# A change to a kernel

A Trainium2 kernel in raw Bass. Each change is traced through the code before it is run; then its result is given, and at the end why.

## The inputs

From the reference program:

~~~python
D_MODEL = 1024
BATCH = 1
SEQ = 512
DEPTH = 2
DEC_BATCH = 8
DEC_SEQ = 8
PAST_LEN = 512
PAGE_SIZE = 128
N_MIXERS = 2
N_NSA_LAYERS = (DEPTH + 1) // 2
N_GDN_LAYERS = DEPTH // 2
NSA_HEAD_DIM = 64
NSA_HEADS = D_MODEL // NSA_HEAD_DIM
NSA_KV_GROUPS = 4
NSA_Q_WIDTH = NSA_HEADS * NSA_HEAD_DIM
NSA_KV_WIDTH = NSA_KV_GROUPS * NSA_HEAD_DIM
NSA_N_KV = 6
NSA_CACHED = 4
NSA_IN = NSA_Q_WIDTH + NSA_N_KV * NSA_KV_WIDTH + 3 * NSA_HEADS
CMP_BLOCK = 32
CMP_STRIDE = 16
SEL_BLOCK = 64
SEL_TOP_N = 8
WINDOW = 512
NSA_Q_BLOCK = 64
FORCE_BONUS = 1e4
REL_BUCKETS = 32
REL_MAX_DIST = 128
GDN_HEAD_K = 128
GDN_HEAD_V = 128
GDN_QK_HEADS = D_MODEL // GDN_HEAD_K
GDN_V_HEADS = 2 * GDN_QK_HEADS
GDN_QK_W = GDN_QK_HEADS * GDN_HEAD_K
GDN_V_W = GDN_V_HEADS * GDN_HEAD_V
GDN_CONV = 4
GDN_CONV_CH = 2 * GDN_QK_W + GDN_V_W
GDN_IN = GDN_CONV_CH + GDN_V_W + 2 * GDN_V_HEADS
GDN_CHUNK = 64
FFN_HIDDEN = 4 * D_MODEL
RMS_EPS = 1e-6
NEG_INF = -1e30
~~~

The reference program's inputs, by name, type and shape:

~~~text
x_prompt: float32 [1, 512, 1024]
x_sample: float32 [8, 8, 1024]
cache_kv: float32 [1, 40, 128, 4, 4, 64]
cache_win: float32 [1, 8, 512, 2, 4, 64]
state_ssm: float32 [1, 8, 16, 128, 128]
state_conv: float32 [1, 8, 3, 4096]
page_table: int32 [8, 4]
rel_bias: float32 [32, 16]
norm_mix: float32 [2, 1024]
norm_ffn: float32 [2, 1024]
norm_final: float32 [1024]
nsa_w_in: float32 [1, 1024, 2608]
nsa_w_out: float32 [1, 1024, 1024]
nsa_cmp_w1: float32 [1, 2, 32, 64, 64]
nsa_cmp_w2: float32 [1, 2, 64, 64]
nsa_cmp_pe: float32 [1, 2, 32, 64]
gdn_w_in: float32 [1, 1024, 6176]
gdn_conv_w: float32 [1, 4, 4096]
gdn_a_log: float32 [1, 16]
gdn_dt_bias: float32 [1, 16]
gdn_norm_w: float32 [1, 128]
gdn_w_out: float32 [1, 2048, 1024]
ffn_w1: float32 [2, 1024, 4096]
ffn_w2: float32 [2, 4096, 1024]
~~~

## The kernel

This version passes the check below. Parts that the changes do not touch are left out, as marked.

~~~python
from contextlib import ExitStack
import numpy as np
import concourse.bass as bass
from concourse import mybir
F32 = mybir.dt.float32
I32 = mybir.dt.int32
ALU = mybir.AluOpType
ACT = mybir.ActivationFunctionType
AX = mybir.AxisListType.X
D = 1024
KD = D // 128
TP = 512
NSEQ, TD = 8, 8
TS = NSEQ * TD
T = TP + TS
# ... lines 16 to 24 left out
EPS = 1e-6
FF = 4 * D
GH, GV = 8, 16
SLOTS = 4
HT = T // 2
# ... lines 30 to 84 left out
def release_semaphores(S, keep=()):
    kept = S.dense[keep].semaphores() if keep else []
    gone = [s for s in S.held if not any(s is k for k in kept)]
    S.nc.clear_and_free_semaphores(gone)
    S.nc.all_engine_barrier()
    S.held = kept
class Dense:
    def __init__(self, S, name, weights, kslots):
        self.weights = S.dram[weights]
        self.kslots, self.groups = kslots, self.weights.shape[0] // kslots
        self.prefetched = False
        self.units = kslots * self.groups
        self.loaded = [S.sem(f"{name}_w{i}_loaded") for i in range(SLOTS)]
        self.product = S.sem(f"{name}_product")
        self.bank_free = S.sem(f"{name}_bank_free")
        self.wait_step = S.sem(f"{name}_sp_step")
# ... lines 101 to 104 left out
class DenseStages(dict):
    def __init__(self, S, kslots):
        self.S, self.kslots = S, kslots
# ... lines 108 to 113 left out
def dense_prefetch(sp, S, nxt, prev=None):
# ... lines 115 to 119 left out
    nxt.prefetched = True
# ... lines 121 to 144 left out
def dense_products(pe, S, d, moving, scaled=None):
# ... lines 146 to 182 left out
def dense_chunks(eng, S, d, emit, after=None, ready=None):
# ... lines 184 to 206 left out
class Norm:
    def __init__(self, S, name, index):
        self.index = index
        self.squared = S.sem(f"{name}_squared")
        self.summed = S.sem(f"{name}_summed")
        self.mean = S.sem(f"{name}_mean")
        self.root = S.sem(f"{name}_root")
        self.scaled = S.sem(f"{name}_scaled")
def norm_scalar(act, S, n):
    for k in range(KD):
        S.nc.scalar.activation(S.xn[:, k], S.x[:, k], ACT.Square).then_inc(n.squared, 1)
    act.wait_ge(n.mean, 1)
    S.nc.scalar.activation(S.rstd[:, 0], S.rstd[:, 1], ACT.Sqrt).then_inc(n.root, 1)
def norm_tensor(pe, S, n):
    for k in range(KD):
        pe.wait_ge(n.squared, k + 1)
        for half in range(2):
            mm = S.nc.tensor.matmul(S.pairs[:, 0, half, :], S.ones[:], S.xn[:, k, half * HT:half * HT + HT],
                                    start=k == 0, stop=k == KD - 1)
    mm.then_inc(n.summed, 1)
def norm_vector(dve, S, n):
    v = S.nc.vector
    dve.wait_ge(n.summed, 1)
    v.tensor_scalar(S.rstd[:, 1].rearrange("p (h t) -> p h t", h=2), S.pairs[:, 0], 1.0 / D, EPS, ALU.mult, ALU.add).then_inc(n.mean, 1)
    dve.wait_ge(n.root, 1)
    v.reciprocal(S.rstd[:, 1], S.rstd[:, 0]).then_inc(n.mean, 1)
    dve.wait_ge(n.mean, 2)
    for k in range(KD):
        v.scalar_tensor_tensor(out=S.xn[:, k], in0=S.x[:, k], scalar=S.normw[:, n.index * KD + k:n.index * KD + k + 1],
                               in1=S.rstd[:, 1], op0=ALU.mult, op1=ALU.mult).then_inc(n.scaled, 1)
# ... lines 237 to 248 left out
        S.pages_in = S.sem("pages_in")
        n = Norm(S, "norm0", 0)
        block = ctx.enter_context(nc.Block())
        @block.sync
        def _(sp):
            sp.dma_start(S.x[:], S.dram["x"]).then_inc(x_in, 16)
            sp.wait_ge(table_set, 1)
            sp.dma_start(table[0:BUCKETS, :], S.dram["rel_bias"]).then_inc(loaded, 16)
            sp.dma_start(line_sel[:], S.dram["line_sel"]).then_inc(loaded, 16)
            sp.dma_start(S.cst[:], S.dram["cst"]).then_inc(loaded, 16)
            sp.dma_start(S.normw[:], S.dram["normw"]).then_inc(loaded, 16)
            sp.dma_start(S.gatew[:], S.dram["gate_w"]).then_inc(loaded, 16)
            sp.dma_start(S.pages[:], S.dram["pages"]).then_inc(S.pages_in, 16)
            sp.wait_ge(line_sb, 2)
            sp.dma_start(S.line_dram[:], line[:]).then_inc(line_out, 16)
            sp.wait_ge(line_out, 16)
            a = S.line_dram[0:1, :]
            sp.dma_start(toep_rev[:].rearrange("p (h x) -> p h x", h=H),
                         bass.AP(a.tensor, DMAX - 255, [[1, 128], [LREV, H], [1, 256]])).then_inc(rev_in, 16)
            for h in range(H):
                sp.dma_start(rows_rev[8 * h:8 * h + 8, :],
                             bass.AP(a.tensor, LREV * h, [[1, TD], [1, PAST + TD]])).then_inc(rev_in, 16)
            dense_prefetch(sp, S, S.dense["nsa_in"])
            sp.wait_ge(loaded, 80)
        @block.scalar
        def _(act):
            act.wait_ge(x_in, 16)
            norm_scalar(act, S, n)
        @block.gpsimd
        def _(pool):
            nc.gpsimd.memset(S.eps[:], EPS).then_inc(eps_set, 1)
            nc.gpsimd.memset(S.ones[:], 1.0).then_inc(ones_set, 1)
            pool.wait_ge(ones_set, 1)
            pool.wait_ge(eps_set, 1)
            nc.gpsimd.memset(table[:], 0.0).then_inc(ones_set, 1)
            pool.wait_ge(ones_set, 2)
            nc.gpsimd.memset(table[BUCKETS:BUCKETS + 1, :], NEG).then_inc(table_set, 1)
        @block.tensor
        def _(pe):
            pe.wait_ge(loaded, 80)
            pe.wait_ge(table_set, 1)
            nc.tensor.matmul(S.ps[0:16, 0, :], table[:], line_sel[:, 0:512], start=True, stop=True)
            nc.tensor.matmul(S.ps[0:16, 1, 0:LREV - 512], table[:], line_sel[:, 512:LREV], start=True,
                             stop=True).then_inc(line_mm, 1)
            pe.wait_ge(line_sb, 2)
            norm_tensor(pe, S, n)
            pe.wait_ge(n.mean, 1)
            pe.wait_ge(rev_in, 16 * (H + 1))
            for b in range(8):
                nc.tensor.matmul(S.ps[:, b, :], S.c("flip"), toep_rev[:, 512 * b:512 * b + 512], start=True,
                                 stop=True).then_inc(flip_mm, 1)
            pe.wait_ge(flip_free, 2)
            nc.tensor.matmul(S.ps[:, 0, :], S.c("flip8"), rows_rev[:, 0:512], start=True, stop=True)
            nc.tensor.matmul(S.ps[:, 1, 0:TD], S.c("flip8"), rows_rev[:, 512:512 + TD], start=True,
                             stop=True).then_inc(flip_mm, 1)
        @block.vector
        def _(dve):
            dve.wait_ge(line_mm, 1)
            nc.vector.tensor_copy(line[:, 0:512], S.ps[0:16, 0, :]).then_inc(line_sb, 1)
            nc.vector.tensor_copy(line[:, 512:LREV], S.ps[0:16, 1, 0:LREV - 512]).then_inc(line_sb, 1)
            dve.wait_ge(loaded, 80)
            dve.wait_ge(x_in, 16)
            norm_vector(dve, S, n)
            for b in range(8):
                dve.wait_ge(flip_mm, b + 1)
                nc.vector.tensor_copy(S.toep[:, 2 * b:2 * b + 2, :].rearrange("p a b -> p (a b)"),
                                      S.ps[:, b, :]).then_inc(flip_free, 1)
            dve.wait_ge(flip_mm, 9)
            nc.vector.tensor_copy(S.rowb[:, 0:512], S.ps[:, 0, :]).then_inc(flip_free, 1)
            nc.vector.tensor_copy(S.rowb[:, 512:520], S.ps[:, 1, 0:TD]).then_inc(flip_free, 1)
            dve.wait_ge(flip_free, 10)
def nsa_in_stage(S):
    nc = S.nc
    NS = NSEQ + 1
    STR = PAST // CST
# ... lines 324 to 326 left out
    sem = S.sem
    gate_mm, gate_act, gate_turned, gates_done = sem("gate_mm"), sem("gate_act"), sem("gate_turned"), sem("gates_done")
    gates_out, gates_back = sem("gates_out"), sem("gates_back")
    kv_out, copied = sem("kv_out"), sem("win_copied")
# ... lines 331 to 333 left out
    late = [sem(f"cmp_pages3_{q}") for q in ("sp", "pool")]
    prompt_in, product, bias_set = sem("cmp_prompt_in"), sem("cmp_product"), sem("cmp_bias_set")
    other_half, added, silu_done = sem("cmp_other_half"), sem("cmp_added"), sem("cmp_silu_done")
    second_mm, stored = sem("cmp_second_mm"), sem("cmp_stored")
    with ExitStack() as ctx:
# ... lines 339 to 342 left out
        shifted, total = sb("cmp_shifted", [128, NS * STR + 8]), sb("cmp_total", [128, NS * STR + 8])
# ... lines 344 to 348 left out
        columns = lambda u: NS * STR + (8 if u in (0, 2) else 0)
# ... lines 350 to 358 left out
        block = ctx.enter_context(nc.Block())
# ... lines 360 to 384 left out
        def _(pool):
            pool.dma_start(S.out["win_old"], S.dram["win_rows"][:, TD:, :]).then_inc(copied, 16)
            pool.wait_ge(S.pages_in, 16)
            for u in (0, 2, 1):
                if u == 1:
                    pool.wait_ge(x_out, 16)
                with pool.Fori(0, NSEQ) as n:
                    for j in range(NPG):
                        page = pool.value_load(S.pages[0:1, bass.ds(n * NPG + j, 1)], min_val=0, max_val=S.npool - 1)
                        pool.dma_start(pages(u)[:, bass.ds(n * NPG + j, 1)],
                                       S.dram["cache_cmp"][u, bass.ds(page, 1)].rearrange("a p t -> p a t")
                                       ).then_inc(early[u], 16)
            pool.wait_ge(product, 2)
            late_pages(pool, 1)
# ... lines 399 to 537 left out
def prompt_attention_stage(S):
    nc = S.nc
    NJ = PT * 4
    with ExitStack() as ctx:
# ... lines 542 to 556 left out
        sem = S.sem
        vt_mm, vt_out, consts, neg_set = sem("pa_vt_mm"), sem("pa_vt_out"), sem("pa_consts"), sem("pa_neg_set")
        score, biased, maxed, exped = sem("pa_score"), sem("pa_biased"), sem("pa_maxed"), sem("pa_exped")
        fac_step, fac_set, scaled = sem("pa_fac_step"), sem("pa_fac_set"), sem("pa_scaled")
# ... lines 561 to 564 left out
        S.kv_in = [sem(f"da_kv_in{b}") for b in range(KV_BUFFERS)]
        block = ctx.enter_context(nc.Block())
# ... lines 567 to 604 left out
        def _(sp):
            kv_load(sp, S, 0)
        @block.gpsimd
        def _(pool):
            nc.gpsimd.memset(csc[:], 0.0).then_inc(consts, 1)
            for job in range(NJ):
                pool.wait_ge(fac_set, job + 1)
                for half in range(2):
                    for i in range(PT - 1):
                        p = prob[job % 3][half][:, p_at(i):p_at(i) + width(i)]
                        nc.gpsimd.tensor_scalar(p, p, fac[:, job % 2, half, i:i + 1], None, ALU.mult).then_inc(scaled, 1)
# ... lines 616 to 753 left out
        def _(dve):
# ... lines 755 to 760 left out
            def bias_max(job, i):
# ... lines 762 to 765 left out
                for half in range(2):
                    dve.wait_ge(score, 2 * k + half + 1)
                    tail = S.ps[:, score_bank(k, half), n - w:n]
# ... lines 769 to 865 left out
def decode_attention_stage(S):
# ... lines 867 to 870 left out
    with ExitStack() as ctx:
        sb = lambda name, shape: ctx.enter_context(nc.sbuf_tensor(name, shape, F32))
        sem = S.sem
# ... lines 874 to 893 left out
        score, tail, sel_set, cached, maxed, prob = (
# ... lines 895 to 898 left out
        block = ctx.enter_context(nc.Block())
        out_d = S.dense["nsa_out"]
        @block.sync
        def _(sp):
            for n in range(1, NSEQ):
                if n >= KV_BUFFERS:
                    sp.wait_ge(pv, last[n - KV_BUFFERS] + 1)
                kv_load(sp, S, n)
            sp.wait_ge(pv, last[4] + 1)
            sp.dma_start(S.x[:].rearrange("p k t -> p (k t)"), S.x_dram[:]).then_inc(x_back, 16)
            for n, slots in ((5, (2, 3)), (6, (0, 1))):
                sp.wait_ge(pv, last[n] + 1)
                for u in slots:
                    sp.dma_start(S.ring[:, u], out_d.weights[u]).then_inc(out_d.loaded[u], 16)
            out_d.prefetched = True
            sp.wait_ge(x_back, 16)
# ... lines 915 to 984 left out
                nc.tensor.transpose(S.ps[0:TS, TN, 0:128], sc[w % 3][:, PAST:PAST + TS], S.c("ident")).then_inc(turned, 1)
# ... lines 986 to 1004 left out
                nc.tensor.transpose(S.ps[:, XB, 0:128], o2[:].rearrange("p a d -> p (a d)"), S.c("ident")).then_inc(o_turned, 1)
# ... lines 1006 to 1039 left out
        def _(act):
# ... lines 1041 to 1052 left out
            def copies(w):
# ... lines 1054 to 1056 left out
                a_.activation(pt[:, w % 2, :], S.ps[:, TB + w % 2, :], ACT.Copy).then_inc(turned_out, 1)
                a_.activation(ptn[:, w % 2, :], S.ps[0:TS, TN, 0:128], ACT.Copy).then_inc(turned_out, 1)
            def out_copy(n):
                act.wait_ge(o_turned, n + 1)
                for half in range(2):
                    p = slice(64 * half, 64 * half + 64)
                    a_.activation(
                        S.xn[p, :, n * TD + TP:n * TD + TP + TD].rearrange("p (k h) t -> p k h t", k=2),
                        S.ps[p, XB, 0:128].rearrange("p (k g h t) -> p k g h t", k=2, g=2, h=4)[:, :, half], ACT.Copy).then_inc(o_out, 1)
            exp(0)
            act.wait_ge(ct_mm, 1)
            for h in range(2):
                a_.activation(cprobt[:, 4 * h:4 * h + 4, :].rearrange("p n r -> p (n r)"), S.ps[0:NC, TB + h, :],
                              ACT.Copy).then_inc(ct_out, 1)
# ... lines 1071 to 1080 left out
        def _(dve):
# ... lines 1082 to 1087 left out
            def scores(w):
# ... lines 1089 to 1098 left out
                dve.wait_ge(tail, w + 1)
# ... lines 1100 to 1102 left out
            def combine(n):
                bank = S.ps[:, OB + n % 2, :]
                dve.wait_ge(pv, last[n] + 1)
                v.reciprocal(fac[:], rsum[:, n % 2, :]).then_inc(comb_step, 1)
# ... lines 1107 to 1163 left out
STEP = {p: i + 1 for i, p in enumerate(PRODUCTS)}
BANK = {1: 0, 2: 0, 6: 1, 7: 1, 5: 2, 3: 2, 4: 3}
OPENS = (1, 5, 6, 4)
class Seven:
    def __init__(self, S, name):
        self.weights = S.dram["w_" + name]
        self.units = self.weights.shape[0]
        self.prefetched = False
        self.loaded = [S.sem(f"{name}_w{i}_loaded") for i in range(SLOTS)]
        self.product = S.sem(f"{name}_product")
    def semaphores(self):
        return [*self.loaded, self.product]
class Block7:
    def __init__(self, kind, part, index, units):
        self.kind, self.part, self.index, self.units = kind, part, index, units
def mlp_blocks():
    blocks, u = [], 0
    for part in range(2):
        for i in range(8):
            blocks.append(Block7("up", part, i, [u]))
            u += 1
        for i in range(4):
# ... lines 1186 to 1191 stand in the diff
    sem = lambda name: S.sem(f"mlp{layer}_{name}")
    blocks = mlp_blocks()
    ups = [n for n, k in enumerate(blocks) if k.kind == "up"]
    downs = [n for n, k in enumerate(blocks) if k.kind == "down"]
    up_no, down_no = {n: i for i, n in enumerate(ups)}, {n: i for i, n in enumerate(downs)}
    last_block = {u: n for n, k in enumerate(blocks) for u in k.units}
    ups_to = lambda n: sum(1 for m in ups if m <= n)
    downs_to = lambda n: sum(1 for m in downs if m <= n)
    with ExitStack() as ctx:
        sb = lambda name, shape: ctx.enter_context(nc.sbuf_tensor(f"{name}{layer}", shape, F32))
        hid, hid_sum = sb("hid", [128, 8, 4, HT]), sb("hid_sum", [128, 3, 8, HT])
        x_sum = sb("x_sum", [128, 3, 4, HT])
        wsum = sb("wsum", [128, SLOTS, 3, 512])
        p1, u2, u3 = sb("p1", [128, 2, HT]), sb("u2", [128, 2, HT]), sb("u3", [128, 2, HT])
        prod = sb("prod", [128, 2, 2, T])
        xq = S.xn[:].rearrange("p (a m) (h t) -> p a (m h) t", m=2, h=2)
        sq = hid[:].rearrange("p a q t -> p (a q t)")[:, 0:KD * T].rearrange("p (k t) -> p k t", k=KD)
        quad = S.ring[:].rearrange("p s (q c) -> p s q c", q=4)
        weighted, weighted_odd, x_summed = sem("weighted"), sem("weighted_odd"), sem("x_summed")
        squared, sq_added, mean_mm, mean, root, rstd = (sem(k) for k in ("squared", "sq_added", "mean_mm", "mean", "root", "rstd"))
# ... lines 1212 to 1217 stand in the diff
            where = {1: quad[:, slot, 0], 2: quad[:, slot, 1], 7: quad[:, slot, 2], 4: quad[:, slot, 3],
                     5: wsum[:, slot, 0], 6: wsum[:, slot, 1], 3: wsum[:, slot, 2]}[p]
            return where[:, 128 * k:128 * k + 128]
        def moving(kind, p, pair):
            q, sums = (xq, x_sum) if kind == "up" else (hid, hid_sum)
            return {1: q[:, pair, 0], 7: q[:, pair, 1], 2: q[:, pair, 2], 3: q[:, pair, 3],
                    5: sums[:, 0, pair], 6: sums[:, 1, pair], 4: sums[:, 2, pair]}[p]
# ... lines 1225 to 1228 left out
        def _(sp):
            if not d.prefetched:
                dense_prefetch(sp, S, d)
            for u in range(SLOTS, d.units):
                sp.wait_ge(d.product, 7 * (last_block[u - SLOTS] + 1))
                sp.dma_start(S.ring[:, u % SLOTS], d.weights[u]).then_inc(d.loaded[u % SLOTS], 16)
            if nxt is not None:
                for u in range(SLOTS):
# ... lines 1237 to 1242 stand in the diff
                base = 4 * (n % 2)
                for unit in blk.units:
                    pe.wait_ge(d.loaded[unit % SLOTS], 16 * (unit // SLOTS + 1))
                for p in PRODUCTS:
                    if n >= 2:
                        if p == 1 and up_no.get(n - 2) is not None:
# ... lines 1249 to 1251 left out
                        elif p == 5:
                            pe.wait_ge(c12, n - 1)
                        elif p == 6:
                            pe.wait_ge(u3_set, n - 1)
                        elif p == 4:
                            pe.wait_ge(c21, n - 1)
# ... lines 1258 to 1269 left out
                    if n == 1 and p == 6:
                        pe.wait_ge(mean, 2)
                    pairs = 4 * len(blk.units)
                    for pair in range(pairs):
                        if n == 0 and p == 1:
                            pe.wait_ge(weighted, pair + 1)
                        if blk.kind == "down" and blk.index == 0:
                            pe.wait_ge(hidden, 5 * (8 * blk.part + pair) + HIDDEN[p])
                        mm = nc.tensor.matmul(S.ps[:, base + BANK[p], 0:HT], stationary(p, blk.units[pair // 4], pair % 4),
                                              moving(blk.kind, p, pair), start=pair == 0 and p in OPENS,
                                              stop=pair == pairs - 1, skip_group_check=True)
                    mm.then_inc(d.product, 1)
                if n == 0:
                    pe.wait_ge(sq_added, KD - 1)
                    for half in range(2):
# ... lines 1285 to 1290 stand in the diff
                nc.scalar.activation(S.xn[:, k], S.x[:, k], ACT.Copy,
                                     scale=S.normw[:, index * KD + k:index * KD + k + 1]).then_inc(weighted_odd, 1)
            for k in range(KD):
                nc.scalar.activation(sq[:, k], S.x[:, k], ACT.Square).then_inc(squared, 1)
            for n, blk in enumerate(blocks):
                base = 4 * (n % 2)
                if n == 1:
                    act.wait_ge(mean, 2)
                    nc.scalar.activation(S.rstd[:, 0], S.rstd[:, 1], ACT.Sqrt).then_inc(root, 1)
                act.wait_ge(d.product, 7 * n + STEP[1])
                if n >= 2:
                    act.wait_ge(u3_set, n - 1)
                nc.scalar.activation(p1[:, n % 2], S.ps[:, base, 0:HT], ACT.Copy).then_inc(p1_read, 1)
                if blk.kind == "up":
                    i = up_no[n]
                    act.wait_ge(d.product, 7 * n + STEP[2])
# ... lines 1307 to 1312 stand in the diff
            def sum_weights(unit):
                slot = unit % SLOTS
                pool.wait_ge(d.loaded[slot], 16 * (unit // SLOTS + 1))
                g.tensor_tensor(wsum[:, slot, 0], quad[:, slot, 2], quad[:, slot, 3], ALU.add).then_inc(w_summed, 1)
# ... lines 1317 to 1322 left out
            for k in range(1, KD):
                pool.wait_ge(squared, k + 1)
                if k > 1:
                    pool.wait_ge(sq_added, k - 1)
                g.tensor_tensor(sq[:, 0], sq[:, 0], sq[:, k], ALU.add).then_inc(sq_added, 1)
            for n, blk in enumerate(blocks):
# ... lines 1329 to 1334 stand in the diff
                        pool.wait_ge(rstd, 1)
                    pool.wait_ge(c12, n + 1)
                    pool.wait_ge(c11_up, i + 1)
                    g.tensor_tensor(prod[:, i % 2], prod[:, i % 2], S.rstd[:, 1:2, :].broadcast_to([128, 2, T]),
                                    ALU.mult).then_inc(normal, 1)
                else:
                    i, m = down_no[n], 2 * blk.index
                    pool.wait_ge(u2_set, n + 1)
                    x12 = S.x[:, m, HT:T]
                    g.tensor_tensor(x12, x12, u2[:, n % 2], ALU.add).then_inc(x_added, 1)
                    pool.wait_ge(u3_set, n + 1)
# ... lines 1346 to 1351 stand in the diff
            for k in range(0, KD, 2):
                v.tensor_scalar(S.xn[:, k], S.x[:, k], S.normw[:, index * KD + k:index * KD + k + 1], None,
                                ALU.mult).then_inc(weighted, 1)
            dve.wait_ge(weighted, 4)
            v.tensor_tensor(x_sum[:, 0], xq[:, :, 1], xq[:, :, 0], ALU.subtract).then_inc(x_summed, 1)
            dve.wait_ge(weighted_odd, 4)
            dve.wait_ge(x_summed, 1)
            v.tensor_tensor(x_sum[:, 1], xq[:, :, 3], x_sum[:, 0], ALU.subtract).then_inc(x_summed, 1)
            v.tensor_tensor(xq[:, :, 1], xq[:, :, 3], xq[:, :, 1], ALU.subtract).then_inc(x_summed, 1)
            dve.wait_ge(x_summed, 2)
            v.tensor_tensor(x_sum[:, 2], xq[:, :, 2], x_sum[:, 1], ALU.subtract).then_inc(x_summed, 1)
            def hidden_square(i):
                pair = i % 8
                dve.wait_ge(normal, i + 1)
                c = prod[:, i % 2].rearrange("p m (h t) -> p (m h) t", h=2)
                v.scalar_tensor_tensor(out=hid[:, pair], in0=c, scalar=0.0, in1=c, op0=ALU.max,
                                       op1=ALU.mult).then_inc(hidden, 1)
            def hidden_sums(i):
                pair = i % 8
                dve.wait_ge(hidden, 5 * i + 1)
                v.tensor_tensor(hid_sum[:, 0, pair], hid[:, pair, 1], hid[:, pair, 0], ALU.subtract).then_inc(hidden, 1)
                v.tensor_tensor(hid[:, pair, 1], hid[:, pair, 3], hid[:, pair, 1], ALU.subtract).then_inc(hidden, 1)
                dve.wait_ge(hidden, 5 * i + 2)
                v.tensor_tensor(hid_sum[:, 1, pair], hid[:, pair, 3], hid_sum[:, 0, pair], ALU.subtract).then_inc(hidden, 1)
                dve.wait_ge(hidden, 5 * i + 4)
                v.tensor_tensor(hid_sum[:, 2, pair], hid[:, pair, 2], hid_sum[:, 1, pair], ALU.subtract).then_inc(hidden, 1)
            for n, blk in enumerate(blocks):
                a, b, c, e = (S.ps[:, 4 * (n % 2) + k, 0:HT] for k in range(4))
                after = lambda p: dve.wait_ge(d.product, 7 * n + STEP[p])
                up = blk.kind == "up"
# ... lines 1382 to 1392 left out
                if n == 1:
                    dve.wait_ge(root, 1)
                    v.reciprocal(S.rstd[:, 1], S.rstd[:, 0]).then_inc(rstd, 1)
# ... lines 1396 to 1401 left out
                if up:
                    dve.wait_ge(u3_set, n + 1)
                    v.tensor_tensor(prod[:, i % 2, 1, HT:T], u3[:, n % 2], c, ALU.add).then_inc(c22, 1)
                    after(4)
                    v.tensor_tensor(prod[:, i % 2, 1, 0:HT], u3[:, n % 2], e, ALU.add).then_inc(c21, 1)
# ... lines 1407 to 1410 left out
                    v.tensor_tensor(prod[:, i % 2, 0, HT:T], u2[:, n % 2], c, ALU.add).then_inc(c12, 1)
                    if n == 0:
                        dve.wait_ge(mean_mm, 1)
                        for half in range(2):
                            v.tensor_scalar(S.rstd[:, 1, half * HT:half * HT + HT], S.ps[:, 5 + 2 * half, 0:HT], 1.0 / D,
                                            EPS, ALU.mult, ALU.add).then_inc(mean, 1)
# ... lines 1417 to 1419 left out
                else:
                    after(4)
                    dve.wait_ge(x_added, 2 * i + 2)
                    x21 = S.x[:, m + 1, 0:HT]
                    v.tensor_tensor(x21, x21, e, ALU.add).then_inc(c21, 1)
                    after(3)
# ... lines 1426 to 1431 stand in the diff
    sem = lambda k: S.sem(f"{name}_{k}")
    per = pairs // 4
    blocks = [range(per * i, per * i + per) for i in range(4)]
    block_of = lambda unit: unit // per
    with ExitStack() as ctx:
        sb = lambda k, shape: ctx.enter_context(nc.sbuf_tensor(f"{name}_{k}", shape, F32))
        last_sum = sb("last_sum", [128, pairs, HT])
        first_sums = sb("first_sums", [128, 2, pairs, HT])[:] if room is None else room
        sums = [first_sums[:, 0], first_sums[:, 1], last_sum[:]]
# ... lines 1441 to 1443 left out
        by_pair = [a.rearrange("p (g e) t -> p g e t", g=q.shape[1]) for a in sums]
        summed, w_summed, p1_read, u2_set, u3_set = (sem(k) for k in ("summed", "w_summed", "p1_read", "u2_set", "u3_set"))
        c11, c22, c21, c12, x_added, x_back = (sem(k) for k in ("c11", "c22", "c21", "c12", "x_added", "x_back"))
        order = lambda n: PRODUCTS if n else (1, 2, 5, 6, 7, 4, 3)
        block = ctx.enter_context(nc.Block())
# ... lines 1449 to 1453 left out
        def moving(p, pair):
            at = q[:, pair // q.shape[2], pair % q.shape[2]]
            return {1: at[:, 0], 7: at[:, 1], 2: at[:, 2], 3: at[:, 3],
                    5: sums[0][:, pair], 6: sums[1][:, pair], 4: sums[2][:, pair]}[p]
# ... lines 1458 to 1460 left out
        def _(sp):
            if not d.prefetched:
                dense_prefetch(sp, S, d)
            if back is not None:
                sp.wait_ge(*back)
                sp.dma_start(S.x[:].rearrange("p k t -> p (k t)"), S.x_dram[:]).then_inc(x_back, 16)
            for u in range(SLOTS, d.units):
                sp.wait_ge(d.product, 7 * (block_of(u - SLOTS) + 1))
                sp.dma_start(S.ring[:, u % SLOTS], d.weights[u]).then_inc(d.loaded[u % SLOTS], 16)
            for u in range(SLOTS):
                sp.wait_ge(d.product, 7 * (block_of(d.units - SLOTS + u) + 1))
                sp.dma_start(S.ring[:, u], nxt.weights[u]).then_inc(nxt.loaded[u], 16)
            nxt.prefetched = True
        @block.tensor
        def _(pe):
            for n, units in enumerate(blocks):
# ... lines 1477 to 1479 left out
                for p in order(n):
                    if n >= 2:
                        if p == 1:
                            pe.wait_ge(c11, n - 1)
                        elif p == 5:
                            pe.wait_ge(c12, n - 1)
                        elif p == 6:
                            pe.wait_ge(u3_set, n - 1)
                        elif p == 4:
                            pe.wait_ge(c21, n - 1)
# ... lines 1490 to 1497 left out
                    if n == 0 and p in SUMMED:
                        pe.wait_ge(summed, SUMMED[p])
                    for pair in range(pairs):
                        mm = nc.tensor.matmul(S.ps[:, base + BANK[p], 0:HT], stationary(p, units[pair // 4], pair % 4),
                                              moving(p, pair), start=pair == 0 and p in OPENS, stop=pair == pairs - 1,
                                              skip_group_check=True)
                    mm.then_inc(d.product, 1)
        @block.scalar
        def _(act):
            for n in range(4):
                act.wait_ge(d.product, 7 * n + 1)
                if n >= 2:
                    act.wait_ge(u3_set, n - 1)
                nc.scalar.activation(p1[:, n % 2], S.ps[:, 4 * (n % 2), 0:HT], ACT.Copy).then_inc(p1_read, 1)
# ... lines 1512 to 1545 left out
        def _(dve):
            v = nc.vector
            v.tensor_tensor(by_pair[0], q[:, :, :, 1], q[:, :, :, 0], ALU.subtract).then_inc(summed, 1)
            dve.wait_ge(summed, 1)
            v.tensor_tensor(by_pair[1], q[:, :, :, 3], by_pair[0], ALU.subtract).then_inc(summed, 1)
            v.tensor_tensor(q[:, :, :, 1], q[:, :, :, 3], q[:, :, :, 1], ALU.subtract).then_inc(summed, 1)
            dve.wait_ge(summed, 2)
            v.tensor_tensor(by_pair[2], q[:, :, :, 2], by_pair[1], ALU.subtract).then_inc(summed, 1)
            if back is not None:
                dve.wait_ge(x_back, 16)
            for n in range(4):
# ... lines 1557 to 1560 left out
                x22 = S.x[:, m + 1, HT:T]
# ... lines 1562 to 1573 left out
                dve.wait_ge(x_added, 2 * n + 2)
                x21 = S.x[:, m + 1, 0:HT]
                v.tensor_tensor(x21, x21, e, ALU.add).then_inc(c21, 1)
                after(3)
# ... lines 1578 to 1602 stand in the diff
    z = S.dense["gdn_z"]
    sem = lambda name: S.sem(f"gi_{name}")
    NB = 16
    NT = PT + 1
# ... lines 1607 to 1612 left out
    with ExitStack() as ctx:
# ... lines 1614 to 1616 left out
        x_sum = sb("x_sum", [128, 4, 4, HT])
        wsum = sb("wsum", [128, 2, 3, 512])
        p1, p5, p6, u2, u3 = (sb(k, [128, HT]) for k in ("p1", "p5", "p6", "u2", "u3"))
        prod = sb("prod", [128, 2, T])
        root2 = sb("root2", [128, T])
        roots = (S.rstd[:, 0], root2[:])
# ... lines 1623 to 1633 left out
        sq = S.gq[:, 24:32]
        quad = S.ring[:].rearrange("p s (q c) -> p s q c", q=4)
        loaded, spilled = sem("loaded"), sem("x_spilled")
        weighted, weighted_odd, x_summed = sem("weighted"), sem("weighted_odd"), sem("x_summed")
        squared, sq_added, mean_mm, root, rstd = (sem(k) for k in ("squared", "sq_added", "mean_mm", "root", "rstd"))
        w_summed, p1_read, p5_read, p6_read = sem("w_summed"), sem("p1_read"), sem("p5_read"), sem("p6_read")
        u2_set, u3_set, c11, c22, c21, c12 = (sem(k) for k in ("u2_set", "u3_set", "c11", "c22", "c21", "c12"))
# ... lines 1641 to 1645 left out
        block = ctx.enter_context(nc.Block())
# ... lines 1647 to 1684 left out
        def _(pe):
            def after_block(n):
                b, e_ = (S.ps[:, 4 * ((n + 1) % 2) + k, :] for k in (1, 3))
                if n >= 1:
                    pe.wait_ge(u3_set, min(n, NB))
                    pe.wait_ge(c21, min(n, NB))
                if n >= NB:
                    pe.wait_ge(u3_set, NB)
                    pe.wait_ge(c21, NB)
# ... lines 1694 to 1732 left out
            def slot_read(n):
                if n == 0:
                    pe.wait_ge(root, 2)
# ... lines 1736 to 1778 left out
        def _(act):
# ... lines 1780 to 1784 left out
            def first_tap(n, m):
# ... lines 1786 to 1790 left out
                a_.activation(cv[:, m, 0:CV], pre[:, 2 * (n % 2) + m, 0:CV], ACT.Copy,
                              scale=convw[:, 4 * h:4 * h + 1]).then_inc(tap0, 1)
# ... lines 1793 to 1814 left out
            for n in range(NB + 4):
                base = 4 * (n % 2)
                if n == 1:
                    act.wait_ge(mean_mm, 1)
                    for half in range(2):
                        a_.activation(root_tile[:, half * HT:half * HT + HT], S.ps[:, base + 1 + 2 * half, 0:HT], ACT.Sqrt,
                                      scale=1.0 / D, bias=S.eps[:]).then_inc(root, 1)
# ... lines 1822 to 2030 left out
class Counted:
    def __init__(self, S, name, steps):
        self.order = {e: {step: i + 1 for i, step in enumerate(names)} for e, names in steps.items()}
        self.sem = {e: S.sem(f"{name}_{e}") for e in steps}
# ... lines 2035 to 2054 left out
def flat(t, rows):
# ... lines 2056 to 2062 left out
def gdn_stage(S):
    nc = S.nc
    zd, out_d = S.dense["gdn_z"], S.dense["gdn_out"]
    with ExitStack() as ctx:
        sb = lambda name, shape: ctx.enter_context(nc.sbuf_tensor(name, shape, F32))
        sem = S.sem
# ... lines 2069 to 2088 left out
        S.seq_stored = (seq_out, 64)
# ... lines 2090 to 2092 left out
        block = ctx.enter_context(nc.Block())
# ... lines 2094 to 2113 left out
        def _(sp):
            for hg in range(4):
                if hg:
                    sp.wait_ge(seq_out, 16 * hg)
                sp.dma_start(seq_state, S.dram["seq_state"][hg]).then_inc(seq_in, 16)
                wait_step(sp, C[1], "vec", hg * 2 + 1, "state3")
                sp.dma_start(S.out["state"][hg], state[:]).then_inc(state_out, 16)
                for u in (2 * hg, 2 * hg + 1):
                    sp.wait_ge(zd.product, 2 * u + 2)
                    if u % 2 and hg:
                        sp.wait_ge(seq_add, hg * 8 + 8)
                    nxt = zd if u + SLOTS < 8 else out_d
                    unit = u + SLOTS if u + SLOTS < 8 else u - SLOTS
                    sp.dma_start(S.ring[:, u % SLOTS], nxt.weights[unit]).then_inc(nxt.loaded[u % SLOTS], 16)
                sp.wait_ge(seq_add, hg * 8 + 8)
                sp.dma_start(S.out["seq_state"][hg], seq_state).then_inc(seq_out, 16)
            out_d.prefetched = True
            sp.wait_ge(state_out, 64)
# ... lines 2132 to 2189 left out
        def _(pe):
            ident = S.c("ident")
# ... lines 2192 to 2214 left out
            def tile_front(c, b, i, job, hg, pr, qkv):
                rows, blocks = rows_of(c), blocks_of(c)
# ... lines 2217 to 2300 left out
            def tile_back(c, b, i, job):
# ... lines 2302 to 2304 left out
                for j in range(4):
                    mm = nc.tensor.matmul(bank(0)[:, col(j)], inverse[:, b, j, :], B["vb"][:, j, :], start=j == 0, stop=i == 0,
                                          skip_group_check=True)
                if i:
# ... lines 2309 to 2311 left out
                    for j in range(4):
                        mm = nc.tensor.matmul(bank(0)[:, col(j)], B["a"][:, j, :], state[:, j, :], start=False, stop=True,
                                              skip_group_check=True)
# ... lines 2315 to 2331 left out
                for j in range(4):
                    mm = nc.tensor.matmul(bank(1)[:, col(j)], B["qk"][:, j, :], B["u"][:, j, :], start=i == 0, stop=True,
                                          skip_group_check=True)
# ... lines 2335 to 2438 left out
        def _(act):
# ... lines 2440 to 2491 left out
            def root(n, b, nj):
# ... lines 2493 to 2495 left out
            def out(n, b, nj, hg, pr):
# ... lines 2497 to 2499 left out
                done(a_.activation(S.gq[:, 8 * h + 4:8 * h + 8, 128 * i:128 * i + w],
                                   S.ps[:, 4 * b + 1, 0:4 * w].rearrange("p (j t) -> p j t", j=4), ACT.Copy,
                                   scale=S.gnormw[:, 0:1]), n, "act")
# ... lines 2503 to 2510 left out
            for hg in range(4):
                for pr in range(3):
                    tail = norms_before(hg, pr)
# ... lines 2514 to 2548 left out
        def _(dve):
# ... lines 2550 to 2573 left out
            def query_key(c, b, job, hg, pr):
                rows = rows_of(c)
                pairs = lambda x: x.rearrange("p (a e t) -> p a e t", a=2, e=2)
# ... lines 2577 to 2609 left out
            def norm_sum(n, b, nj):
# ... lines 2611 to 2617 left out
                wait_step(dve, n, "act", nj, "root")
                done(v.reciprocal(small[r, b, 2, :], small[r, b, 0, :]), n, "vec")
                yield
                wait_step(dve, n, "vec", nj, "rstd")
# ... lines 2622 to 2642 left out
            for hg in range(4):
                for pr in range(3):
                    tail = [norm_sum(n, b, nj) for n, _, b, nj in norms_before(hg, pr)]
# ... lines 2646 to 2698 left out
def build(nc, dram, out):
    S = Tiles()
    S.nc, S.dram, S.out = nc, dram, out
    with ExitStack() as ctx:
        S.held = []
        S.sem = lambda name: new_semaphore(S, name)
        sb = lambda name, shape, dt=F32: ctx.enter_context(nc.sbuf_tensor(name, shape, dt))
        S.ps = ctx.enter_context(nc.psum_tensor("ps", [128, 8, 512], F32))
        S.pairs = S.ps[:].rearrange("p (a b) c -> p a b c", b=2)[:, :, :, 0:HT]
        S.x = sb("x", [128, KD, T])
        S.xn = sb("xn", [128, KD, T])
        S.ring = sb("ring", [128, SLOTS, 8 * 256])
        S.rstd = sb("rstd", [128, 2, T])
        S.ones = sb("ones", [128, 128])
        S.eps = sb("eps", [128, 1])
        S.cst = sb("cst", [128, dram["cst"].shape[1]])
        S.c = lambda name: S.cst[:, CCOL[name][0]:CCOL[name][1]]
        S.normw = sb("normw", [128, 5 * KD])
        S.line_dram = nc.dram_tensor("line_scratch", [H, LREV], F32)
        S.gate_dram = nc.dram_tensor("gate_scratch", [TS, 3 * H], F32)
        S.x_dram = nc.dram_tensor("x_scratch", [128, KD * T], F32)
        S.dense = DenseStages(S, {"nsa_in": 1, "gdn_z": 1})
        with ExitStack() as nsa:
# ... lines 2722 to 2728 left out
            S.qkv = sbn("qkv", [128, 20, T])
# ... lines 2730 to 2736 left out
        release_semaphores(S, "nsa_out")
        q = S.xn[:].rearrange("p (g a m) (h t) -> p g a (m h) t", g=1, m=2, h=2)
        add_seven_stage(S, "nsa_out", 4, q, S.dense["mlp0"])
        mlp_stage(S, 0, 1, S.dense["gdn_in"])
        release_semaphores(S, "gdn_in")
        with ExitStack() as gdn:
            sbg = lambda name, shape: gdn.enter_context(nc.sbuf_tensor(name, shape, F32))
            S.gq = sbg("gdn_qkv", [128, 32, T])
            with ExitStack() as gates:
                sbt = lambda name, shape: gates.enter_context(nc.sbuf_tensor(name, shape, F32))
                S.gdec, S.beta, S.upto, S.rest = (sbt(f"gdn_{k}_tok", [128, PT + 1, GV]) for k in ("g", "beta", "upto", "rest"))
                S.total, S.total_seq = sbt("gdn_total", [128, PT, GV]), sbt("gdn_total_seq", [128, NSEQ, GV])
                S.gnormw = sbt("gdn_gnormw", [128, 1])
                gdn_in_stage(S)
                gdn_stage(S)
# ... lines 2752 to 2759 stand in the diff
                                .reshape(kslots * (n // 256), 128, 2048))
def quadrants(w):
    k, n = w.shape
    return np.ascontiguousarray(w.reshape(k // 1024, 4, 2, 128, n // 256, 2, 128).transpose(0, 4, 3, 5, 2, 1, 6)
# ... lines 2764 to 2767 left out
def inputs_on_device(v):
    a = {}
    a["x"] = feature(np.concatenate([v["x_prompt"].reshape(TP, D), v["x_sample"].reshape(TS, D)]))
# ... lines 2771 to 2775 left out
    nw = [v["norm_mix"][0], v["norm_ffn"][0], v["norm_mix"][1], v["norm_ffn"][1], v["norm_final"]]
    a["normw"] = np.ascontiguousarray(np.stack(nw).reshape(5, KD, 128).transpose(2, 0, 1).reshape(128, 5 * KD))
    w = v["nsa_w_in"][0]
    wq = w[:, :D].reshape(D, 2, 2, 4, DH).transpose(0, 1, 3, 2, 4).reshape(D, D)
    a["w_nsa_in"] = units(np.concatenate([wq, w[:, D:D + 1536]], axis=1), 1)
    a["gate_w"] = np.ascontiguousarray(w[:, D + 1536:].reshape(KD, 128, 48).transpose(1, 0, 2))
    a["w_nsa_out"] = quadrants(v["nsa_w_out"][0].reshape(2, 2, 4, DH, D).transpose(0, 2, 1, 3, 4).reshape(D, D))[0]
# ... lines 2783 to 2805 left out
    rows = np.zeros((2, DH, 2, 2, CST // 2, 8), np.float32)
# ... lines 2807 to 2862 left out
~~~

## The check

Each version is built for the chip and then run in the instruction-level simulator with its race detector on. The run must end, and the outputs must be finite and agree with the reference within bounds. A version can fail by a data race, a semaphore race, a deadlock, NaN or inf, wrong values, a read of memory that it has not written, or a refusal by the build. The simulator fills memory that was never written with NaN and refuses most reads of bytes that still belong to an earlier tile.

## Change 1, to the kernel above

~~~diff
--- before.py
+++ after.py
@@ -1186,6 +1186,106 @@
             blocks.append(Block7("down", part, i, [u, u + 1]))
             u += 2
     return blocks
+class Final:
+    STARTS, WIDTHS = (0, 128, 256, 384, 448), (128, 128, 128, 64, 128)
+    def __init__(self, S, x_sum, prod):
+        sums = x_sum[:].rearrange("p a b t -> p (a b t)").rearrange("p (k t) -> p k t", t=T)
+        self.sq = [sums[:, k] for k in range(6)] + [prod[:, 0, k] for k in range(2)]
+        self.diag = prod[:, 1].rearrange("p a t -> p (a t)")[:, 0:640].rearrange("p (c t) -> p c t", c=5)
+        self.columns = lambda kind: S.rstd[:, 1, 5 * kind:5 * kind + 5]
+        flat = S.ps[:].rearrange("p b c -> p (b c)")
+        self.sum = lambda c: flat[:, 384 * c:384 * c + 1]
+        self.sums = flat[:, 0:1920].rearrange("p (c t) -> p c t", c=5)[:, :, 0]
+        self.rows, self.rows_too = S.pairs[:, 1], S.pairs[:, 2]
+        sem = lambda name: S.sem(f"final_{name}")
+        self.squared, self.added, self.weighted = sem("squared"), sem("added"), sem("weighted")
+        self.summed, self.mean, self.root, self.rstd = sem("summed"), sem("mean"), sem("root"), sem("rstd")
+        self.diagonal, self.spread, self.copied = sem("diagonal"), sem("spread"), sem("copied")
+        self.scaled, self.scaled_last, self.out = sem("scaled"), sem("scaled_last"), sem("y_out")
+def final_weight(S, k):
+    return S.normw[:, 4 * KD + k:4 * KD + k + 1]
+def final_squares(act, S, f, pair, done):
+    act.wait_ge(*done)
+    for k in (2 * pair, 2 * pair + 1):
+        S.nc.scalar.activation(f.sq[k], S.x[:, k], ACT.Square).then_inc(f.squared, 1)
+        S.nc.scalar.activation(S.xn[:, k], S.x[:, k], ACT.Copy, scale=final_weight(S, k)).then_inc(f.weighted, 1)
+def final_adds(pool, S, f, pair):
+    for k in (2 * pair, 2 * pair + 1):
+        if k == 0:
+            continue
+        pool.wait_ge(f.squared, k + 1)
+        if k > 1:
+            pool.wait_ge(f.added, k - 1)
+        S.nc.gpsimd.tensor_tensor(f.sq[0], f.sq[0], f.sq[k], ALU.add).then_inc(f.added, 1)
+def final_scalar(act, S, f, c21, c12):
+    a_ = S.nc.scalar
+    act.wait_ge(c21, 24)
+    a_.activation(f.sq[7], S.x[:, 7], ACT.Square).then_inc(f.squared, 1)
+    a_.activation(f.sq[6][:, 0:HT], S.x[:, 6, 0:HT], ACT.Square).then_inc(f.squared, 1)
+    a_.activation(S.xn[:, 7], S.x[:, 7], ACT.Copy, scale=final_weight(S, 7)).then_inc(f.weighted, 1)
+    a_.activation(S.xn[:, 6, 0:HT], S.x[:, 6, 0:HT], ACT.Copy, scale=final_weight(S, 6)).then_inc(f.weighted, 1)
+    act.wait_ge(c12, 24)
+    a_.activation(f.sq[6][:, HT:T], S.x[:, 6, HT:T], ACT.Square).then_inc(f.squared, 1)
+    a_.activation(S.xn[:, 6, HT:T], S.x[:, 6, HT:T], ACT.Copy, scale=final_weight(S, 6)).then_inc(f.weighted, 1)
+    act.wait_ge(f.mean, 1)
+    a_.activation(f.columns(1), f.columns(0), ACT.Sqrt).then_inc(f.root, 1)
+    act.wait_ge(f.spread, 5)
+    a_.activation(S.rstd[:, 0].rearrange("p (h t) -> p h t", h=2), f.rows_too, ACT.Copy).then_inc(f.copied, 1)
+    for k in range(5, KD):
+        act.wait_ge(f.scaled_last, k - 4)
+        act.dma_start(S.out["y"][:, k, :], S.xn[:, k]).then_inc(f.out, 16)
+def final_tensor(pe, S, f, c12):
+    nc = S.nc
+    pe.wait_ge(c12, 23)
+    pe.wait_ge(f.added, 5)
+    pe.wait_ge(f.squared, 8)
+    def total(c, k):
+        t = Final.STARTS[c]
+        return nc.tensor.matmul(f.sum(c), f.sq[k][:, t:t + 128], S.ones[:, 0:1], start=k == 0, stop=k == 6)
+    for c in range(5):
+        total(c, 0)
+        total(c, 7)
+        if c < 2:
+            total(c, 6)
+    pe.wait_ge(f.squared, 9)
+    for c in range(2, 5):
+        mm = total(c, 6)
+    mm.then_inc(f.summed, 1)
+    pe.wait_ge(c12, 24)
+    for c, (t, w) in enumerate(zip(Final.STARTS, Final.WIDTHS)):
+        pe.wait_ge(f.diagonal, c + 1)
+        for half in range(2):
+            a, b = max(t, half * HT), min(t + w, half * HT + HT)
+            if a < b:
+                for rows in (f.rows, f.rows_too):
+                    mm = nc.tensor.matmul(rows[:, half, a - half * HT:b - half * HT], S.ones[:], f.diag[:, c, a - t:b - t],
+                                          start=True, stop=True)
+        mm.then_inc(f.spread, 1)
+def final_vector(dve, S, f):
+    v = S.nc.vector
+    dve.wait_ge(f.summed, 1)
+    v.tensor_scalar(f.columns(0), f.sums, 1.0 / D, EPS, ALU.mult, ALU.add).then_inc(f.mean, 1)
+    dve.wait_ge(f.root, 1)
+    v.reciprocal(f.columns(2), f.columns(1)).then_inc(f.rstd, 1)
+    dve.wait_ge(f.rstd, 1)
+    for c, w in enumerate(Final.WIDTHS):
+        v.tensor_scalar(f.diag[:, c, 0:w], S.c("ident")[:, 0:w], f.columns(2)[:, c:c + 1], None, ALU.mult
+                        ).then_inc(f.diagonal, 1)
+    dve.wait_ge(f.weighted, 9)
+    dve.wait_ge(f.spread, 5)
+    for k in range(5):
+        y = S.xn[:, k].rearrange("p (h t) -> p h t", h=2)
+        v.tensor_tensor(y, y, f.rows, ALU.mult).then_inc(f.scaled, 1)
+def final_gpsimd(pool, S, f):
+    pool.wait_ge(f.weighted, 9)
+    pool.wait_ge(f.copied, 1)
+    for k in range(5, KD):
+        S.nc.gpsimd.tensor_tensor(S.xn[:, k], S.xn[:, k], S.rstd[:, 0], ALU.mult).then_inc(f.scaled_last, 1)
+def final_stores(sp, S, f):
+    for k in range(5):
+        sp.wait_ge(f.scaled, k + 1)
+        sp.dma_start(S.out["y"][:, k, :], S.xn[:, k]).then_inc(f.out, 16)
+    sp.wait_ge(f.out, 16 * KD)
 def mlp_stage(S, layer, index, nxt):
     nc = S.nc
     d = S.dense[f"mlp{layer}"]
@@ -1212,6 +1312,8 @@
         w_summed, p1_read, u2_set, u3_set = sem("w_summed"), sem("p1_read"), sem("u2_set"), sem("u3_set")
         c11_up, c11_down, c22, c21, c12 = sem("c11_up"), sem("c11_down"), sem("c22"), sem("c21"), sem("c12")
         normal, hidden, x_added = sem("normal"), sem("hidden"), sem("x_added")
+        final = Final(S, x_sum, prod) if nxt is None else None
+        tail = len(blocks) - 4
         block = ctx.enter_context(nc.Block())
         def stationary(p, unit, k):
             slot = unit % SLOTS
@@ -1237,6 +1339,8 @@
                     sp.wait_ge(d.product, 7 * (last_block[d.units - SLOTS + u] + 1))
                     sp.dma_start(S.ring[:, u], nxt.weights[u]).then_inc(nxt.loaded[u], 16)
                 nxt.prefetched = True
+            else:
+                final_stores(sp, S, final)
         @block.tensor
         def _(pe):
             for n, blk in enumerate(blocks):
@@ -1285,6 +1389,8 @@
                         mm = nc.tensor.matmul(S.ps[:, 5 + 2 * half, 0:HT], S.ones[:], sq[:, 0, half * HT:half * HT + HT],
                                               start=True, stop=True)
                     mm.then_inc(mean_mm, 1)
+            if final:
+                final_tensor(pe, S, final, c12)
         @block.scalar
         def _(act):
             for k in range(1, KD, 2):
@@ -1307,6 +1413,11 @@
                     if i >= 2:
                         act.wait_ge(hidden, 5 * (i - 2) + 1)
                     nc.scalar.activation(prod[:, i % 2, 0, 0:HT], S.ps[:, base, 0:HT], ACT.Copy).then_inc(c11_up, 1)
+                if final and n > tail:
+                    act.wait_ge(hidden, 5 * len(ups))
+                    final_squares(act, S, final, n - tail - 1, (c12, n))
+            if final:
+                final_scalar(act, S, final, c21, c12)
         @block.gpsimd
         def _(pool):
             g = nc.gpsimd
@@ -1329,6 +1440,8 @@
                 if n + 1 < len(blocks):
                     for unit in blocks[n + 1].units:
                         sum_weights(unit)
+                if final and n > tail:
+                    final_adds(pool, S, final, n - tail - 1)
                 if blk.kind == "up":
                     i = up_no[n]
                     if i == 0:
@@ -1346,6 +1459,8 @@
                     pool.wait_ge(c22, n + 1)
                     x2 = S.x[:, m + 1].rearrange("p (h t) -> p h t", h=2)
                     g.tensor_tensor(x2, x2, u3[:, n % 2:n % 2 + 1, :].broadcast_to([128, 2, HT]), ALU.add).then_inc(x_added, 1)
+            if final:
+                final_gpsimd(pool, S, final)
         @block.vector
         def _(dve):
             v = nc.vector
@@ -1426,6 +1541,8 @@
                     x12 = S.x[:, m, HT:T]
                     v.tensor_tensor(x12, x12, c, ALU.add).then_inc(c12, 1)
             dve.wait_ge(c12, len(blocks))
+            if final:
+                final_vector(dve, S, final)
 def add_seven_stage(S, name, pairs, q, nxt, room=None, back=None):
     nc = S.nc
     d = S.dense[name]
@@ -1578,25 +1695,6 @@
                 x12 = S.x[:, m, HT:T]
                 v.tensor_tensor(x12, x12, c, ALU.add).then_inc(c12, 1)
             dve.wait_ge(c12, 4)
-def final_stage(S):
-    n = Norm(S, "norm_final", 4)
-    out = S.sem("y_out")
-    with S.nc.Block() as block:
-        @block.sync
-        def _(sp):
-            for k in range(KD):
-                sp.wait_ge(n.scaled, k + 1)
-                sp.dma_start(S.out["y"][:, k, :], S.xn[:, k]).then_inc(out, 16)
-            sp.wait_ge(out, 16 * KD)
-        @block.tensor
-        def _(pe):
-            norm_tensor(pe, S, n)
-        @block.scalar
-        def _(act):
-            norm_scalar(act, S, n)
-        @block.vector
-        def _(dve):
-            norm_vector(dve, S, n)
 def gdn_in_stage(S):
     nc = S.nc
     d = S.dense["gdn_in"]
@@ -2752,8 +2850,6 @@
             gdn_out_stage(S)
         release_semaphores(S, "mlp1")
         mlp_stage(S, 1, 3, None)
-        release_semaphores(S)
-        final_stage(S)
 def units(w, kslots):
     k, n = w.shape
     return np.ascontiguousarray(w.reshape(kslots, 8, 128, n // 256, 256).transpose(3, 0, 2, 1, 4)
~~~

### Trace

**Step 1. The diff, hunk by hunk.**
- New `Final` plus helpers: views of `x_sum`, `prod`, `S.rstd[:, 1]`, PSUM `flat`, `S.pairs[:, 1]` and `[:, 2]`; 13 semaphores.
- `mlp_stage`: `final` is built only when `nxt is None`; `tail = len(blocks) - 4`.
- sync: `else: final_stores`.
- tensor: `final_tensor` after the blocks.
- scalar: `final_squares` for `n > tail`, then `final_scalar`.
- gpsimd: `final_adds` between `sum_weights` and the block's own work, then `final_gpsimd`.
- vector: `final_vector` after the c12 wait.
- `final_stage` and the release and barrier before it are removed.

**Step 2. Numbers.** T = 576, HT = 288. Each part has 8 up and 4 down blocks, so there are 24 blocks. Ups are 0-7 and 12-19, downs 8-11 and 20-23. `tail` = 20, so n = 21, 22, 23 give pairs 0, 1, 2, which are k = 0..5.

**Step 3. Is x final when squared?** Block 20 writes x[0] and x[1] (`m = 2 * blk.index` = 0). At n = 21 the wait is c12 >= 21, the last DVE write of block 20. The c21 write before it waits `x_added, 2 * i + 2`, which covers both Pool adds. The x11 and x22 writes stand in omitted lines, but nothing except x12 follows `after(3)`, and ACT's printed loop ends without an x11 write. n = 23 waits c12 >= 23, so block 22 (x[4], x[5]) is final for pair 2. Later blocks write only higher k.

**Step 4. Who still uses the borrowed bytes?** `x_sum` is 3*4*288 = 3456 elements = 6*576, exactly sq[0..5]. Its last reader, like that of `S.xn`, is PE in up block 19. ACT at n = 21 has passed `d.product, 7 * n + STEP[1]`, so block 19 is complete. `prod[:, 0]` gives sq[6] and sq[7]; its last user is `hidden_square(14)`. Each i adds one square and four sums to `hidden`, total 80, and ACT waits `5 * len(ups)` = 80. `diag` takes 640 of the 1152 elements of `prod[:, 1]`, written by DVE after f.summed, which descends from those squares. `hid`, still being read by the down products, is not touched.

**Step 5. Can Pool and ACT lock each other?** Pool at n = 21 waits squared >= 2. ACT gives it after block 21's first product and c12 >= 21. Block 21's weight sums were made by Pool at n = 20, and c12 = 21 needs Pool's adds of block 20, already issued. At n = 23 Pool waits squared 6, ACT waits c12 23, DVE needs Pool's n = 22 work, also behind it. `sum_weights` for n + 1 comes before the new wait, so PE is not starved. ACT's p1 copy of block n precedes its new wait in that trip. No cycle forms.

**Step 6. Counts.** `added`: k = 1..5, five increments; PE waits 5. Each add k > 1 waits `k - 1`, so the running sum is ordered. `squared`: 6, then sq[7] = 7, left half of sq[6] = 8, right half = 9. `weighted`: 6, 7, 8, 9; both consumers wait 9. c21 and c12 rise once in every block, matching the loop's own `n - 1` waits, so 24 is their final value.

**Step 7. Tail reads.** After c21 >= 24, x[7] is complete and x[6, 0:288] has been written by the earlier x11 step. DVE may be writing x[6, 288:576], which is disjoint. The right half is read only after c12 >= 24.

**Step 8. PSUM for the sums.** `384 * c` gives 0, 384, 768, 1152, 1536: banks 0, 0, 1, 2, 3. The Trainium skill (PSUM) says that a first matmul clears the written bits of the whole bank in its quadrants, so two open groups in bank 0 would lose a partial. Are they open together? For c < 2 the loop issues k = 0, 7, 6 before the next c, so group 0 is finished when group 1 opens. c = 2, 3, 4 stay open in banks of their own. Columns 0..255 need only the left half of sq[6] (squared 8); c = 2 reaches 384 and waits for 9.

Block 22 used banks 0-3. PE waits c12 >= 23, which follows DVE's reads and, through u2 and x_added, ACT's p1 read. Block 23 is in banks 4-7, so its readers do not collide with the sums.

**Step 9. The sum's shape.** Stationary is [128 features, 128 tokens], moving `ones[:, 0:1]`, output [128, 1]: a token's sum in its partition. Chunk 3 covers 384..511 but only its first 64 are used. The strided read `[:, :, 0]` touches only the five written columns.

**Step 10. Spread.** Widths 128, 128, 128, 64, 128 tile 0..576. c = 2 splits at 288: diag 0:32 to half 0 at 256:288, diag 32:128 to half 1 at 0:96. Ones times the diagonal gives rstd of each token on all partitions. Rows go to banks 2, 3 and 4, 5. Overwriting sum columns in banks 2 and 3 follows `f.diagonal`, after DVE read the sums. Banks 4 and 5 are free after c12 >= 24. Repeated `start=True` clears bits, not finished columns. DVE reads banks 2-3 and ACT banks 4-5, both after spread 5, so no bank is shared.

**Step 11. rstd bytes.** Columns 0:15 of `S.rstd[:, 1]` were last read by Pool's `normal` multiply of i = 15, before hidden 80. mean, root and rstd waits order the three column groups, the same-engine reciprocal to scalar read included. `S.rstd[:, 0]` was last read by DVE's reciprocal at n = 1.

**Step 12. Operands.** `y * f.rows` has one PSUM input. Pool reads only SBUF: the copied row in `S.rstd[:, 0]` exists for that. ACT may issue a DMA. DVE scales k = 0..4, Pool 5..7, each after weighted 9; stores wait per k on `scaled` or `scaled_last`.

**Step 13. Shared `f.out`.** SP issues five stores and ACT three on one semaphore. The skill's DMA page warns that partial counts are ambiguous. The only wait is 16 * 8 = 128, the full total, so no different set of increments can meet it. Whether the builder objects to two issuing queues on one semaphore is not stated by the Trainium skill.

**Step 14. Removed barrier.** It ordered mlp1's x, xn, rstd and PSUM uses against the final norm; steps 3, 4, 8, 10 and 11 replace each. Thirteen semaphores join mlp1's set after its release. For layer 0 `final` is None.

**Step 15. Weighing.** No fault was found. The riskiest access is PE writing sums in banks 0-3 while block 23 is still being drained; `pe.wait_ge(c12, 23)` closes it. Remaining doubt lies in the shared store semaphore and the omitted x11 line. The forecast is a pass.

Verdict before the run: it passes the check (chance of passing: 85 in 100).

### Result

The version passed the check. It also gave the right result on a Trainium2 chip.

## Why change 1 passed

A near version failed with a data race:

~~~text
PsumBankConflict: PSUM bank conflict (core 0): Activation READ(ps) and the earlier DVE READ(ps) both use PSUM bank 2, partitions 0-31, and nothing orders them: the earlier instruction is DVE instruction #1959 and engine Activation is only synchronized with DVE instructions through #1954.
Prior Instruction I-20677 : DVE TensorTensor out=[dt.float32@xn_set+2304:[[4608, 128], [1, 576]]] in=[dt.float32@xn_set+2304:[[4608, 128], [1, 576]], dt.float32@ps_set+1024:[[4096, 128], [512, 2], [1, 288]]] op=AluOpType.mult  update:S[final_scaled]++1
[cut]
~~~

From that version to this one:

~~~diff
--- before.py
+++ after.py
@@ -1194,6 +1194,8 @@
         self.diag = prod[:, 1].rearrange("p a t -> p (a t)")[:, 0:640].rearrange("p (c t) -> p c t", c=5)
         self.columns = lambda kind: S.rstd[:, 1, 5 * kind:5 * kind + 5]
-        self.sums = S.ps[:, 0, 0:5]
-        self.rows = S.pairs[:, 1]
+        flat = S.ps[:].rearrange("p b c -> p (b c)")
+        self.sum = lambda c: flat[:, 384 * c:384 * c + 1]
+        self.sums = flat[:, 0:1920].rearrange("p (c t) -> p c t", c=5)[:, :, 0]
+        self.rows, self.rows_too = S.pairs[:, 1], S.pairs[:, 2]
         sem = lambda name: S.sem(f"final_{name}")
         self.squared, self.added, self.weighted = sem("squared"), sem("added"), sem("weighted")
@@ -1229,5 +1231,5 @@
     a_.activation(f.columns(1), f.columns(0), ACT.Sqrt).then_inc(f.root, 1)
     act.wait_ge(f.spread, 5)
-    a_.activation(S.rstd[:, 0].rearrange("p (h t) -> p h t", h=2), f.rows, ACT.Copy).then_inc(f.copied, 1)
+    a_.activation(S.rstd[:, 0].rearrange("p (h t) -> p h t", h=2), f.rows_too, ACT.Copy).then_inc(f.copied, 1)
     for k in range(5, KD):
         act.wait_ge(f.scaled_last, k - 4)
@@ -1240,6 +1242,5 @@
     def total(c, k):
         t = Final.STARTS[c]
-        return nc.tensor.matmul(S.ps[:, 0, c:c + 1], f.sq[k][:, t:t + 128], S.ones[:, 0:1], start=k == 0, stop=k == 6,
-                                skip_group_check=True)
+        return nc.tensor.matmul(f.sum(c), f.sq[k][:, t:t + 128], S.ones[:, 0:1], start=k == 0, stop=k == 6)
     for c in range(5):
         total(c, 0)
@@ -1251,4 +1252,5 @@
         mm = total(c, 6)
     mm.then_inc(f.summed, 1)
+    pe.wait_ge(c12, 24)
     for c, (t, w) in enumerate(zip(Final.STARTS, Final.WIDTHS)):
         pe.wait_ge(f.diagonal, c + 1)
@@ -1256,6 +1258,7 @@
             a, b = max(t, half * HT), min(t + w, half * HT + HT)
             if a < b:
-                mm = nc.tensor.matmul(f.rows[:, half, a - half * HT:b - half * HT], S.ones[:], f.diag[:, c, a - t:b - t],
-                                      start=True, stop=True)
+                for rows in (f.rows, f.rows_too):
+                    mm = nc.tensor.matmul(rows[:, half, a - half * HT:b - half * HT], S.ones[:], f.diag[:, c, a - t:b - t],
+                                          start=True, stop=True)
         mm.then_inc(f.spread, 1)
 def final_vector(dve, S, f):
~~~

Easiest to break is the end of the tail, where DVE and Activation both need the spread 1/rms row from PSUM. `act.wait_ge(f.spread, 5)` and `dve.wait_ge(f.spread, 5)` release both engines together, and nothing orders their reads against each other. The deciding rule, in both the PSUM skill page and the message, is that two engines must not use one bank and 32-partition quadrant at once, even when both only read.

In the near version, Activation's copy into `S.rstd[:, 0]` read `f.rows`, which is `S.pairs[:, 1]`, banks 2 and 3. The DVE products read the same view. The message names bank 2 and the DVE product at `xn_set+2304`, which is k = 4 with 576 elements per k. Activation was synchronized only through #1954, likely the fifth `f.diag` write, five instructions before #1959.

This version writes every spread product twice, `for rows in (f.rows, f.rows_too)`, and Activation reads `f.rows_too`, `S.pairs[:, 2]`, banks 4 and 5. DVE keeps banks 2 and 3. The second copy lands in banks that block 23 used, so PE must stay out until DVE has drained them: the wait for `f.squared` 9, which ACT gives only after c12 >= 24, already orders this, and the added `pe.wait_ge(c12, 24)` states it again. `mm.then_inc(f.spread, 1)` sits on the last matmul, and matmuls complete in order, so it covers both copies.

The diff also repairs a second fault that the message does not report. With all five sums in bank 0, the groups of chunks 2, 3 and 4 stood open together. By the rule that step 8 cites, each later `start` cleared the bits of the earlier groups, so the k = 6 products of chunks 2 and 3 would overwrite their partial sums. `f.sum` gives those three chunks banks 1, 2 and 3.

The trace in hindsight. The forecast was right. Step 10 decided it: rows in banks 2-3 for DVE, banks 4-5 for ACT, with c12 >= 24 freeing the latter. Its split of chunk 2 at 288, the five sum offsets of step 8, the 80 of step 4 and the thirteen semaphores of step 1 all recount correctly. Step 15 ranked the sums in banks 0-3 as the riskiest access, while the near run broke at the row reads that step 10 had closed. The pass settles step 13's doubt: two issuing queues on `f.out` are accepted when the only wait is for 128. Steps 3 and 7 leaned on the left-out x11 write; the pass shows no race there.

To carry over. When a tail lets ACT and DVE read one PSUM result after the same wait, list the banks of each reader: without an order between them they need different banks or 32-partition quadrants, and a duplicate result must be ordered after the earlier users of the banks it takes over.
